# A change to a kernel

A Trainium2 kernel in Tile. Each change is traced through the code before it is run; then its result is given, and at the end why.

## The inputs

From the reference program:

~~~python
D_MODEL = 1024
BATCH = 1
SEQ = 1024
DEPTH = 1
DEC_BATCH = 8
DEC_SEQ = 4
PAST_LEN = 8192
PAGE_SIZE = 128
N_META = 16
D_FF = 2816
GLA_HEADS = 4
GLA_DK = D_MODEL // (2 * GLA_HEADS)
GLA_DV = D_MODEL // GLA_HEADS
GLA_GATE_RANK = 16
GLA_GATE_TAU = 16.0
GLA_CHUNK = 64
S5_WIDTH = D_MODEL
S5_GROUP = 16
S5_GROUPS = S5_WIDTH // S5_GROUP
S5_STATE = 64
EPS = 1e-6
IN_SPLITS = (GLA_HEADS * GLA_DK, GLA_HEADS * GLA_DK, GLA_HEADS * GLA_DV, GLA_HEADS * GLA_DV,
             GLA_GATE_RANK, S5_WIDTH, D_MODEL, D_MODEL)
IN_COLS = sum(IN_SPLITS)
kernel_name = "gla_s5_gated_hybrid_step"
F32 = jnp.float32
_first_inputs = setup_inputs
_narrow_inputs = setup_inputs
~~~

The reference program's inputs, by name, type and shape:

~~~text
x_prompt: float32 [1, 1024, 1024]
x_sample: float32 [8, 4, 1024]
state_gla: float32 [1, 8, 4, 128, 256]
state_s5_re: float32 [1, 8, 64, 64]
state_s5_im: float32 [1, 8, 64, 64]
meta_tokens: float32 [16, 1024]
norm_ffn1: float32 [1, 1024]
ffn1_w_gate: float32 [1, 1024, 2816]
ffn1_w_up: float32 [1, 1024, 2816]
ffn1_w_down: float32 [1, 2816, 1024]
norm_mix: float32 [1, 1024]
w_in: float32 [1, 1024, 6160]
gla_w_gate_up: float32 [1, 16, 512]
gla_b_gate: float32 [1, 512]
gla_norm: float32 [1, 1024]
gla_w_out: float32 [1, 1024, 1024]
s5_a_re: float32 [1, 64, 64]
s5_a_im: float32 [1, 64, 64]
s5_log_dt: float32 [1, 64]
s5_b_re: float32 [1, 64, 64, 16]
s5_b_im: float32 [1, 64, 64, 16]
s5_c_re: float32 [1, 64, 16, 64]
s5_c_im: float32 [1, 64, 16, 64]
s5_d: float32 [1, 64, 16]
s5_w_glu_a: float32 [1, 1024, 1024]
s5_w_glu_b: float32 [1, 1024, 1024]
w_out: float32 [1, 1024, 1024]
norm_ffn2: float32 [1, 1024]
ffn2_w_gate: float32 [1, 1024, 2816]
ffn2_w_up: float32 [1, 1024, 2816]
ffn2_w_down: float32 [1, 2816, 1024]
norm_final: float32 [1024]
~~~

## The kernel

This version passes the check below. Parts that the changes do not touch are left out, as marked.

~~~python
from contextlib import ExitStack
import numpy as np
import concourse.bass as bass
from concourse import mybir
from concourse.masks import make_identity
P = 128
FT, FR, I32 = mybir.dt.float32, mybir.dt.float32r, mybir.dt.int32
AF, OP = mybir.ActivationFunctionType, mybir.AluOpType
EPS = 1e-6
GATE_TAU = 16.0
QSCALE = 128 ** -0.5
MAGIC = 12582912.0
TWO_PI_HI = 6.28125
TWO_PI_LO = 0.0019353071795864769
class Ops:
    def __init__(self, nc):
        self.nc = nc
    def tt(self, out, a, b, op, eng=None):
        (eng or self.nc.vector).tensor_tensor(out=out, in0=a, in1=b, op=op)
    def mul(self, out, a, b, eng=None):
        self.tt(out, a, b, OP.mult, eng)
    def add(self, out, a, b, eng=None):
        self.tt(out, a, b, OP.add, eng)
    def sub(self, out, a, b, eng=None):
        self.tt(out, a, b, OP.subtract, eng)
    def ts(self, out, a, s1, op0, s2=None, op1=None, eng=None):
        kw = {} if op1 is None else dict(op1=op1)
        (eng or self.nc.vector).tensor_scalar(out=out, in0=a, scalar1=s1, scalar2=s2, op0=op0, **kw)
    def stt(self, out, a, s, b, op0, op1):
        self.nc.vector.scalar_tensor_tensor(out=out, in0=a, scalar=s, in1=b, op0=op0, op1=op1)
    def cmul(self, ore, oim, ar, ai, br, bi, t1, t2, engs=None):
        e1, e2 = engs or (None, None)
        self.mul(t1, ar, br, e1)
        self.mul(t2, ai, bi, e2)
        self.mul(ore, ar, bi, e1)
        self.mul(oim, ai, br, e2)
        self.add(oim, ore, oim, e2)
        self.sub(ore, t1, t2, e1)
# ... lines 39 to 69 left out
    k, th, q, wr, wi, t1, t2 = (T(n) for n in ("yk", "th", "q", "wr", "wi", "u1", "u2"))
# ... lines 71 to 89 left out
    for _ in range(3):
# ... lines 91 to 114 left out
def s5_powers(o, apr, api, L, br):
    (t1, t2) = L
    n = 1
    while n < 8:
        h = min(n, 8 - n)
        o.cmul(apr[:, n + 1:n + 1 + h], api[:, n + 1:n + 1 + h],
               apr[:, 1:1 + h], api[:, 1:1 + h],
               br(apr[:, n:n + 1], h), br(api[:, n:n + 1], h), t1[:, :h], t2[:, :h])
        n += h
        yield
class S5:
    NT = 146
    def __init__(self, ctx, tc, nc, A, ps_sm, par, ident, dram):
        self.tc, self.nc, self.A, self.ps_sm = tc, nc, A, ps_sm
        self.par, self.ident, self.dram = par, ident, dram
        self.o = Ops(nc)
        self.bp = ctx.enter_context(tc.tile_pool(name="s5base", bufs=1))
        b = self.bp
        self.apr = b.tile([P, 9, 32], FT, name="apr")
        self.api = b.tile([P, 9, 32], FT, name="api")
        self.cf = [b.tile([P, 32], FT, name=f"cf{i}") for i in range(2)]
        self.r8 = b.tile([P, 32], FT, name="r8")
        self.wp = [b.tile([P, 8, 32], FT, name=f"wp{i}") for i in range(2)]
        self.delta = b.tile([P, 16], FT, name="delta")
        self.pg = b.tile([64, 129], FT, name="pg")
        nc.sync.dma_start(self.pg, A["par2"])
        self.Ad = [dram.tile([8, 64, 64], FT, name=f"Ad{i}") for i in range(2)]
        self.kd = [dram.tile([P, 8, 16], FT, name=f"kd{i}") for i in range(8)]
        self.ub = [dram.tile([P, 8, self.NT], FT, name=f"ub{i}") for i in range(8)]
        self.yb = [dram.tile([P, 8, 138], FT, name=f"yb{i}") for i in range(8)]
    def base(self):
# ... lines 146 to 151 left out
        with self.tc.tile_pool(name="s5t", bufs=1) as tp:
            T = lambda n: tp.tile([P, 32], FT, name="a" + n)
# ... lines 154 to 156 left out
            nc.vector.tensor_copy(self.api[:, 1], d["Ei"])
            nc.gpsimd.memset(self.apr[:, 0], 1.0)
            nc.gpsimd.memset(self.api[:, 0], 0.0)
            nc.vector.tensor_copy(self.cf[0], d["cr"])
            nc.vector.tensor_copy(self.cf[1], d["ci"])
            L = [tp.tile([P, 4, 32], FT, name=f"L{i}") for i in range(2)]
            yield from s5_powers(o, self.apr, self.api, L, lambda a, h: a.to_broadcast([P, h, 32]))
            yield
            o.ts(self.r8, d["er"], 1.0, OP.add)
# ... lines 166 to 170 left out
            nc.vector.tensor_copy(w[1], d["wi"])
            src = w
            for i in range(-3, 8):
                dst = w if i < 0 else [self.wp[0][:, i], self.wp[1][:, i]]
                if i < 0 or i > 0:
                    o.mul(t1, src[0], src[0])
# ... lines 177 to 184 left out
                    o.mul(dst[1], dst[1], t1)
                else:
                    nc.vector.tensor_copy(dst[0], src[0])
                    nc.vector.tensor_copy(dst[1], src[1])
                src = dst
                yield
        with self.tc.tile_pool(name="s5t2", bufs=1) as tp:
            pg = self.pg
            def T2(n):
                one = n in ("dt",) or (n[0] == "d" and n != "den")
                return tp.tile([64, 1 if one else 64], FT, name="b" + n)
            d = yield from s5_base(o, nc, T2, pg[:, 0:64], pg[:, 64:128], pg[:, 128:129], [64, 64])
            pr = [tp.tile([64, 9, 64], FT, name=f"pr{i}") for i in range(2)]
            o.ts(pr[0][:, 1], d["Er"], 1.0, OP.add)
            nc.vector.tensor_copy(pr[1][:, 1], d["Ei"])
            L = [tp.tile([64, 4, 64], FT, name=f"LL{i}") for i in range(2)]
            yield from s5_powers(o, pr[0], pr[1], L, lambda a, h: a.to_broadcast([64, h, 64]))
            yield
            cp = [tp.tile([64, 8, 64], FT, name=f"cp{i}") for i in range(2)]
            crb, cib = (d[n][:, None, :].to_broadcast([64, 4, 64]) for n in ("cr", "ci"))
            nc.vector.tensor_copy(cp[0][:, 0], d["cr"])
            nc.vector.tensor_copy(cp[1][:, 0], d["ci"])
            for l in (1, 4):
                r = slice(l, l + 4)
                o.cmul(cp[0][:, r], cp[1][:, r], pr[0][:, r], pr[1][:, r], crb, cib, L[0], L[1])
                yield
            for i in range(2):
                for l in range(8):
                    nc.sync.dma_start(self.Ad[i][7 - l], cp[i][:, l])
            yield
    def open_pools(self, ctx, pool):
        self.tp = pool(ctx, "s5tab", bufs=2)
        self.wk = b = pool(ctx, "s5wk")
        nc, A = self.nc, self.A
        self.h0 = b.tile([P, 64, 8], FT, name="h0")
        self.xs = [b.tile([P, 32, 8], FT, name=f"xs{i}") for i in range(2)]
        self.fin = b.tile([P, 64], FT, name="fin")
        self.blk = [b.tile([P, 4, 32], FT, name=f"blk{i}") for i in range(2)]
        nc.sync.dma_start(self.h0, A["s5h0"])
        for t in self.blk:
            nc.gpsimd.memset(t, 0.0)
        self.u_done = set()
        self.toep = [self.wk.tile([P, 8, P], FT, name=f"toep{i}") for i in range(2)]
        for t in self.toep:
            nc.gpsimd.memset(t, 0.0)
        self.ust = [self.wk.tile([P, 8, self.NT], FT, name=n, bufs=2 if n == "U" else 1) for n in ("U", "ust")]
        for t in self.ust:
            nc.gpsimd.memset(t[:, 4:8, 0:8], 0.0)
            nc.gpsimd.memset(t[:, 0:4, 138:146], 0.0)
    def put_u(self, k, t0, n, ps, last):
        nc = self.nc
        st = self.ust[min(k, 1)]
        npr = min(1024, t0 + n) - t0
        c0 = 10 + t0 // 8
        nc.scalar.activation(out=st[:, :, c0:c0 + npr // 8],
                             in_=ps[:, 0:npr].rearrange("p (n s) -> p s n", s=8), func=AF.Copy)
        if last:
            smp = ps[:, npr:npr + 32].rearrange("p (n s) -> p s n", s=4)
            nc.scalar.activation(out=st[:, 0:4, 0:8], in_=smp, func=AF.Copy)
            nc.scalar.activation(out=st[:, 4:8, 138:146], in_=smp, func=AF.Copy)
            nc.scalar.activation(out=st[:, :, 8:10],
                                 in_=ps[:, npr + 32:npr + 48].rearrange("p (n s) -> p s n", s=8), func=AF.Copy)
            nc.scalar.dma_start(self.ub[k], st)
            self.u_done.add(k)
    def tables(self, k):
        nc, o, A, tp = self.nc, self.o, self.A, self.tp
        js = slice(4 * k, 4 * k + 4)
        v, g = nc.vector, nc.gpsimd
        at = [tp.tile([P, 512], FT, name=f"at{i}", bufs=1) for i in range(2)]
        bt = [tp.tile([P, 512], FT, name=f"bt{i}", bufs=1) for i in range(2)]
        for i in range(2):
            nc.sync.dma_start(at[i], self.Ad[i][:, 8 * k:8 * k + 8, :].rearrange("s g p -> s (g p)")[:, None, :]
                              .to_broadcast([8, 16, 512]))
            nc.sync.dma_start(bt[i], A[("s5bT_re", "s5bT_im")[i]][:, 512 * k:512 * k + 512][None, :, :]
                              .to_broadcast([8, 16, 512]))
        cb = [tp.tile([P, 4, 16], FT, name=f"cb{i}", bufs=1) for i in range(4)]
        for t, n in zip(cb, ("s5c_re", "s5c_im", "s5b_re", "s5b_im")):
            nc.sync.dma_start(t, A[n][:, js])
        yield
        ca = [tp.tile([P, 4, 9, 16], FT, name=f"ca{i}", bufs=1) for i in range(2)]
        t = [tp.tile([P, 4, 9, 16], FT, name=f"ct{i}", bufs=1) for i in range(2)]
# ... lines 266 to 275 left out
        u = [tp.tile([P, 4, 16], FT, name=f"bu{i}", bufs=1) for i in range(4)]
# ... lines 277 to 292 left out
        cx = tp.tile([P, 8, P], FT, name="cx")
# ... lines 294 to 300 left out
        kl = tp.tile([P, 8, 16], FT, name="kl", bufs=1)
# ... lines 302 to 304 left out
        rot = [tp.tile([P, 4, 130], FT, name=f"rot{i}") for i in range(2)]
        nc.gpsimd.memset(rot[0][:, :, 0:1], 1.0)
        nc.gpsimd.memset(rot[1][:, :, 0:1], 0.0)
        q = [tp.tile([P, 4, 9, 16], FT, name=f"ct{i}", bufs=1).rearrange("p a b c -> p (a b c)")[:, :256]
             .rearrange("p (j n) -> p j n", j=4) for i in range(2)]
# ... lines 310 to 322 left out
        bx = tp.tile([P, 8, 2, 64], FT, name="bx", bufs=1)
        bv = [bx[:, :, i, :] for i in range(2)]
        V = lambda a: a.rearrange("p (g q) -> p g q", q=64)
        for i in range(2):
            x = [tp.tile([P, 4, 9, 16], FT, name=f"ct{c}", bufs=1).rearrange("p a b c -> p (a b c)")[:, :512] for c in range(2)]
            o.mul(x[0], at[0], bt[i])
            o.mul(x[1], at[1], bt[1 - i], g)
            (o.sub, o.add)[i](bv[i], V(x[0]), V(x[1]))
            if i == 0:
                yield
        self.tab = getattr(self, "tab", {})
        self.tab[k] = (cx, bx, toep, rot)
    def loadu(self, k):
        assert k in self.u_done
        U = self.wk.tile([P, 8, self.NT], FT, name="U", bufs=2)
        ubv = self.ub[k].rearrange("(g c) s n -> s c g n", c=16)
        for s in range(8):
            self.nc.sync.dma_start(U[16 * s:16 * s + 16], ubv[s])
        self.U = getattr(self, "U", {})
        self.U[k] = U
    def states(self, k):
        nc, o, wk = self.nc, self.o, self.wk
        js = slice(4 * k, 4 * k + 4)
        v, g = nc.vector, nc.gpsimd
        cx, bx, toep, rot = self.tab.pop(k)
        U = self.U.pop(k)
        X = [wk.tile([P, 4, 138], FT, name=f"X{i}") for i in range(2)]
        d0 = wk.tile([P, 4, 130], FT, name="d0")
        nc.gpsimd.tensor_copy(d0, self.r8[:, js, None].to_broadcast([P, 4, 130]))
        nc.gpsimd.memset(d0[:, :, 0:1], 0.0)
        for b in range(4):
            px = self.ps_sm()
            for h in range(2):
                nc.tensor.matmul(px[:, h * 138:h * 138 + 138], bx[:, 2 * b + h].rearrange("p i q -> p (i q)"),
                                 U[:, 2 * b + h, 8:146], start=True, stop=True)
            for h in range(2):
                for i in range(2):
                    dst, src = X[i][64 * h:64 * h + 64, b], px[64 * i:64 * i + 64, h * 138:h * 138 + 138]
                    if h == 0 or i == 0:
                        nc.scalar.activation(out=dst, in_=src, func=AF.Copy)
                    else:
                        v.tensor_copy(dst, src)
        yield
        xr, xi = X[0][:, :, 0:130], X[1][:, :, 0:130]
        for i in range(2):
            g.tensor_copy(self.xs[i][:, js], X[i][:, :, 130:138])
        t = [wk.tile([P, 4, 130], FT, name=f"st{i}") for i in range(4)]
        o.mul(t[1], rot[1], xi, g)
        o.mul(t[0], rot[0], xr)
        o.mul(t[3], rot[1], xr, g)
        o.mul(t[2], rot[0], xi)
        yield
        G, S = (t[0], t[2]), (t[1], t[3])
        o.add(G[0], t[0], t[1])
        o.sub(G[1], t[2], t[3])
        F = lambda a: a.rearrange("p j n -> p (j n)")
        for i in range(2):
            v.tensor_tensor_scan(F(S[i]), F(d0), F(G[i]), 0.0, OP.mult, OP.add)
        yield
        HT = wk.tile([P, 8, 139], FT, name="HT", bufs=2)
        g.tensor_copy(HT[:, :, 0:8], self.h0[:, 8 * k:8 * k + 8])
        g.memset(HT[:, :, 8:9], 0.0)
        z = (xr, t[0], xi, t[2])
        o.mul(z[1], rot[1], S[1], g)
        o.mul(z[0], rot[0], S[0])
        o.mul(z[3], rot[0], S[1], g)
        o.mul(z[2], rot[1], S[0])
        HV = HT.rearrange("p (j h) n -> p h j n", h=2)
        yield
        for h in range(2):
            r = slice(64 * h, 64 * h + 64)
            o.sub(HV[0:64, h, :, 9:139], z[0][r], z[1][r])
            o.add(HV[64:128, h, :, 9:139], z[2][r], z[3][r])
        g.tensor_copy(self.fin[:, 8 * k:8 * k + 8, None], HT[:, :, 138:139])
        self.out_args = (toep, cx, HT, U)
    def outputs(self, k, dst):
        nc, wk = self.nc, self.wk
        v = nc.vector
        toep, cx, HT, U = self.out_args
        yield
        ysb = wk.tile([P, 8, 138], FT, name="ysb")
        for b in range(4):
            py = self.ps_sm()
            for h in range(2):
                q = 2 * b + h
                nc.tensor.matmul(py[:, h * 138:h * 138 + 138], toep[:, q], U[:, q, 0:138], start=True, stop=False)
                nc.tensor.matmul(py[:, h * 138:h * 138 + 138], cx[:, q], HT[:, q, 0:138], start=False, stop=True)
            nc.scalar.activation(out=ysb[:, 2 * b:2 * b + 2].rearrange("p g n -> p (g n)"), in_=py[:, :276], func=AF.Copy)
            if b == 1:
                yield
        ybv = self.yb[k].rearrange("(g c) t n -> t c g n", c=16)
        for s in range(8):
            nc.sync.dma_start(ybv[s], ysb[16 * s:16 * s + 16])
        yield
        yield
        yt = wk.tile([P, 8, 138], FT, name="ysb")
        nc.sync.dma_start(yt, self.yb[k])
        yield
        yield
        y5 = wk.tile([P, NT2], FT, name="y5")
        nc.scalar.activation(out=y5[:, 0:1024].rearrange("p (n s) -> p s n", s=8), in_=yt[:, :, 10:138], func=AF.Gelu_apprx_tanh)
        nc.scalar.activation(out=y5[:, 1024:1056].rearrange("p (n s) -> p s n", s=4), in_=yt[:, 0:4, 0:8], func=AF.Gelu_apprx_tanh)
        nc.scalar.dma_start(dst, y5)
    def finish(self):
        nc, o = self.nc, self.o
        nc.sync.dma_start(self.A["o_s5fin"], self.fin)
        q = [self.wk.tile([P, 4, w], FT, name=n).rearrange("p j n -> p (j n)")[:, :256].rearrange("p (j b) -> p j b", b=8)
             for n, w in (("st0", 130), ("st1", 130), ("st2", 130), ("st3", 130), ("X0", 138), ("X1", 138))]
        nc.sync.dma_start(q[4], self.A["s5h0p_re"])
        nc.sync.dma_start(q[5], self.A["s5h0p_im"])
        ar, ai = (x[:, 4, :, None].to_broadcast([P, 32, 8]) for x in (self.apr, self.api))
        o.cmul(q[0], q[1], ar, ai, q[4], q[5], q[2], q[3])
        for i in range(2):
            o.add(q[i], q[i], self.xs[i])
            nc.sync.dma_start(self.A["o_s5smp"][i], q[i])
CH3 = [(0, 256), (256, 384), (640, 432)]
CH2 = [(0, 256), (256, 384), (640, 416)]
NMAX = 432
NT3, NT2 = 1072, 1056
FGROUPS = [[4 * i + j for j in range(4)] for i in range(5)] + [[20, 21]]
class Weights:
    AHEAD_SPLIT, AHEAD_LOAD = 2, 4
    def __init__(self, ctx, tc, nc, src, order):
        self.nc, self.src, self.order = nc, src, order
        self.rp = ctx.enter_context(tc.tile_pool(name="wraw", bufs=2))
        self.hp = ctx.enter_context(tc.tile_pool(name="wspl", bufs=3))
        self.nl = self.ns = 0
        self.raw, self.hl = {}, {}
    def load_to(self, n):
        while self.nl <= min(n, len(self.order) - 1):
            t = self.rp.tile([P, 1024], FT, name="wr")
            self.nc.sync.dma_start(t, self.src[self.order[self.nl]])
            self.raw[self.nl] = t
            self.nl += 1
    def split_to(self, n):
        while self.ns <= min(n, len(self.order) - 1):
            self.load_to(self.ns)
            r = self.raw.pop(self.ns)
            h = self.hp.tile([P, 1024], FR, name="wh")
            l = self.hp.tile([P, 1024], FR, name="wl")
            self.nc.scalar.activation(out=h, in_=r, func=AF.Copy)
            self.nc.vector.tensor_tensor(out=l, in0=r, in1=h.bitcast(FT), op=OP.subtract)
            self.hl[self.ns] = (h, l)
            self.ns += 1
    def get(self, i, oldest=None):
        first = i if oldest is None else oldest
        self.split_to(i)
        self.split_to(first + self.AHEAD_SPLIT)
        self.load_to(first + self.AHEAD_LOAD)
        for k in [k for k in self.hl if k < first]:
            del self.hl[k]
        return self.hl[i]
def build(ctx, tc, nc, A):
    o = Ops(nc)
    v, g, act, pe = nc.vector, nc.gpsimd, nc.scalar, nc.tensor
    E = ctx.enter_context
    def pool(ctx_, name, bufs=1, side="left"):
        return ctx_.enter_context(tc.tile_pool(name=name, bufs=bufs, side=side, reuse_waits="tile"))
    cs = pool(ctx, "const")
    dram = E(tc.tile_pool(name="scratch", bufs=1, space=bass.MemoryType.DRAM))
    ps = E(tc.tile_pool(name="psum", bufs=4, space=bass.MemoryType.PSUM))
    def ps_mm():
        return ps.tile([P, 512], FT, name="mm")
    def ps_sm():
        return ps.tile([P, 512], FT, name="sm")
    par = cs.tile([P, 148], FT, name="par")
    ident = cs.tile([P, P], FT, name="ident")
    eps = cs.tile([P, 1], FT, name="eps")
    one1 = cs.tile([P, 1], FT, name="one1")
# ... lines 492 to 494 left out
    W = Weights(ctx, tc, nc, A["wst"], A["order"])
    xa = pool(ctx, "acts")
    class Sched:
        def __init__(self):
            self.gens, self.n, self.q = [], 0, []
        def later(self, d, fn):
            self.q.append((self.n + d, fn))
        def slot(self):
            self.n += 1
            due = [f for (t, f) in self.q if t <= self.n]
            self.q = [(t, f) for (t, f) in self.q if t > self.n]
            for f in due:
                f()
            for gen in list(self.gens):
                if next(gen, "end") == "end":
                    self.gens.remove(gen)
        def flush(self):
            while self.q:
                self.slot()
        def drain(self, *gens):
            while any(x in self.gens for x in gens) if gens else self.gens:
                self.slot()
        def add(self, gen, wait=0):
            if wait:
                self.later(wait, lambda: self.gens.append(gen))
            else:
                self.gens.append(gen)
            return gen
    sch = Sched()
    def new_x(ch):
        return [tuple(xa.tile([P, 8, n], FR, name=f"x{i}{c}") for i in "hl") for c, (t0, n) in enumerate(ch)]
    def split(xh, xl, t, eng=None):
        act.activation(out=xh, in_=t, func=AF.Copy)
        (eng or v).tensor_tensor(out=xl, in0=t, in1=xh.bitcast(FT), op=OP.subtract)
    def group(ws, x, n, off=0, nk=8):
        p = ps_mm()[:, :n]
        wh, wl = ws
        for k in range(nk):
            b = slice(P * (off + k), P * (off + k + 1))
            xh, xl = x[k]
            pe.matmul(p, wh[:, b], xh, start=(k == 0), stop=False)
            pe.matmul(p, wh[:, b], xl, start=False, stop=False)
            pe.matmul(p, wl[:, b], xh, start=False, stop=(k == nk - 1))
        return p
    def xk(x, c):
        return [(x[c][0][:, k], x[c][1][:, k]) for k in range(8)]
    def tiles(jobs, ch, x, head=False, pair=False):
        jobs = list(jobs)
        seq = []
        cs_ = range(len(ch))
        if head:
            a, b = jobs[:2]
            seq += [(j, c, a[0]) for j in (a, b) for c in cs_[:-1]]
            seq += [(a, cs_[-1], a[0]), (b, cs_[-1], None)]
            jobs = jobs[2:]
        if pair:
            for a, b in zip(jobs[::2], jobs[1::2]):
                seq += [(j, c, a[0]) for c in cs_ for j in (a, b)]
        else:
            seq += [(j, c, None) for j in jobs for c in cs_]
        for (i, ev), c, old in seq:
            p = group(W.get(i, old), xk(x(c), c), ch[c][1])
            ev(c, ch[c][0], ch[c][1], p)
            sch.slot()
    def rsqrt(tp, src, n, scale, rows=P):
        x, y, t = (tp.tile([P, 4], FT, name=f"rq{i}", bufs=2)[:rows, :n] for i in range(3))
        s = tp.tile([P, 4], I32, name="rqs", bufs=2)[:rows, :n]
# ... lines 562 to 565 left out
        for _ in range(3):
            if n == 1:
                o.ts(t, y, y, OP.mult, x, OP.mult)
                o.ts(y, t, 1.5, OP.add, y, OP.mult)
            else:
                o.mul(t, y, y)
                o.mul(t, t, x)
                o.stt(y, t, 1.5, y, OP.add, OP.mult)
        return y
    class Norm:
        def __init__(self, tp, ch, h, gcol, out=None):
            self.tp, self.ch, self.h, self.gcol, self.out = tp, ch, h, gcol, out
            self.acc, self.x = {}, {}
            self.done = set()
        def add(self, c, m):
            n = self.ch[c][1]
            if c not in self.acc:
                self.acc[c] = self.tp.tile([P, NMAX], FT, name="nacc", bufs=2)[:, :n]
                act.activation(out=self.acc[c], in_=self.h[c][:, m], func=AF.Square)
            else:
                q = self.tp.tile([P, NMAX], FT, name="nsq", bufs=2)[:, :n]
                act.activation(out=q, in_=self.h[c][:, m], func=AF.Square)
                o.add(self.acc[c], self.acc[c], q)
        def sums(self, c):
            n = self.ch[c][1]
            self.cuts = [min(j, n - P) for j in range(0, n, P)]
            p = ps_sm()
            for j, q in enumerate(self.cuts):
                pe.matmul(p[:, j:j + 1], self.acc[c][:, q:q + P], one1, start=True, stop=True)
            self.rs = rsqrt(self.tp, p[:, 0:len(self.cuts)], len(self.cuts), 1.0 / 1024)
        def apply(self, c):
            t0, n = self.ch[c]
            r = ps_sm()[:, :n]
            for j, q in enumerate(self.cuts):
                pe.matmul(r[:, q:q + P], self.rs[:, j:j + 1].to_broadcast([P, P]), ident, start=True, stop=True)
            if self.out is None:
                self.x[c] = tuple(xa.tile([P, 8, n], FR, name=f"x{i}{c}") for i in "hl")
            for k in range(8):
                t = self.tp.tile([P, NMAX], FT, name="at", bufs=2)[:, :n]
                o.stt(t, self.h[c][:, k], par[:, self.gcol + k:self.gcol + k + 1], r, OP.mult, OP.mult)
                if self.out is None:
                    split(self.x[c][0][:, k], self.x[c][1][:, k], t, eng=g if k % 2 else v)
                else:
                    nc.sync.dma_start(self.out[:, k, t0:t0 + n], t)
            self.done.add(c)
        def fin(self, c, d=None):
            if d is None:
                self.sums(c)
                self.apply(c)
            else:
                sch.later(d, lambda: self.sums(c))
                sch.later(d + 1, lambda: self.apply(c))
        def get(self, c):
            while c not in self.done:
                sch.slot()
            return self.x
    def ffn(i, ch, h, xget, tp, nxt, corder):
        cs_ = range(len(ch))
        for gi, fs in enumerate(FGROUPS):
            kf = len(fs)
            nm = 8 // kf
            ah, al, sg = {}, {}, {}
            def ev_gate(c, t0, n, p, f):
                sg[c, f] = tp.tile([P, NMAX], FT, name="sg", bufs=4)
                act.activation(out=sg[c, f][:, :n], in_=p, func=AF.Silu)
            def ev_up(c, t0, n, p, f):
                t = tp.tile([P, NMAX], FT, name="at", bufs=2)[:, :n]
                o.mul(t, p, sg.pop((c, f))[:, :n])
                ah[c, f] = tp.tile([P, n], FR, name=f"ah{c}{f % 4}")
                al[c, f] = tp.tile([P, n], FR, name=f"al{c}{f % 4}")
                split(ah[c, f], al[c, f], t)
            jobs = []
            for f in fs:
                jobs.append((i, lambda c, t0, n, p, f=f: ev_gate(c, t0, n, p, f)))
                jobs.append((i + 1, lambda c, t0, n, p, f=f: ev_up(c, t0, n, p, f)))
                i += 2
            tiles(jobs, ch, xget, head=gi == 0)
            last = gi == len(FGROUPS) - 1
            def down(c, m):
                n = ch[c][1]
                p = group(W.get(i + m // nm, i if last else None), [(ah[c, f], al[c, f]) for f in fs], n,
                          off=(m % nm) * kf, nk=kf)
                o.stt(h[c][:, m], p, 0.5, h[c][:, m], OP.mult, OP.add)
            if not last:
                for m in range(8):
                    for c in cs_:
                        down(c, m)
                        sch.slot()
            else:
                for c in corder:
                    for m in range(8):
                        down(c, m)
                        nxt.add(c, m)
                        sch.slot()
                    nxt.fin(c, 3)
            i += 8 // nm
        return i
    hsp = dram.tile([P, 8, NT2], FT, name="h_spill")
    s5ctx = ctx.enter_context(ExitStack())
    c1 = ExitStack()
    hp = pool(c1, "h1", side="right")
    tp = pool(c1, "f1", side="right")
    h = [hp.tile([P, 8, n], FT, name=f"h{c}") for c, (t0, n) in enumerate(CH3)]
    for q in range(4):
        nc.sync.dma_start(h[0][:, 2 * q:2 * q + 2], A["xT"][:, 2 * q:2 * q + 2, 0:CH3[0][1]])
    nc.sync.dma_start(par, A["par"])
    W.load_to(0)
    for q in range(2):
        nc.sync.dma_start(h[1][:, 4 * q:4 * q + 4], A["xT"][:, 4 * q:4 * q + 4, CH3[1][0]:CH3[2][0]])
    W.load_to(1)
    for q in range(2):
        nc.sync.dma_start(h[2][:, 4 * q:4 * q + 4], A["xT"][:, 4 * q:4 * q + 4, CH3[2][0]:])
    n1 = Norm(tp, CH3, h, 0)
    for c in range(3):
        for m in range(8):
            n1.add(c, m)
        if c == 0:
            W.split_to(0)
            n1.fin(c)
        else:
            if c == 1:
                W.split_to(1)
            n1.fin(c, 2 * c - 1)
    s5 = S5(s5ctx, tc, nc, A, ps_sm, par, ident, dram)
    sch.add(s5.base(), wait=12)
    n2 = Norm(tp, CH3, h, 8)
    wi = ffn(0, CH3, h, n1.get, tp, n2, (0, 1, 2))
    sch.drain()
    while 2 not in n2.done:
        sch.slot()
    for c, (t0, n) in enumerate(CH2):
        nc.sync.dma_start(hsp[:, :, t0:t0 + n], h[c][:, :, :n])
    c1.close()
    ga = dram.tile([8, P, NT2], FT, name="gate_a")
    gb = dram.tile([8, P, NT2], FT, name="gate_b")
    y5d = dram.tile([8, P, NT2], FT, name="y5")
    c1 = ExitStack()
    tp = pool(c1, "p2")
    s5.open_pools(c1, pool)
    def s5_chain():
        for _ in s5.tables(0):
            yield
        for k in range(8):
            s5.loadu(k)
            yield
            gens = [s5.states(k)] + ([s5.tables(k + 1)] if k < 7 else [])
            while gens:
                for x in list(gens):
                    if next(x, "end") == "end":
                        gens.remove(x)
                if gens:
                    yield
            sch.add(s5.outputs(k, y5d[k]))
    sch.add(s5_chain())
    tiles([(wi + k, lambda c, t0, n, p, k=k: s5.put_u(k, t0, n, p, c == 2)) for k in range(8)], CH3, n2.get, head=True)
    wi += 8
    def ev_gate(c, t0, n, p, dst, m):
        t = tp.tile([P, NMAX], FT, name="gt", bufs=2)[:, :n]
        act.activation(out=t, in_=p, func=AF.Sigmoid)
        nc.scalar.dma_start(dst[m, :, t0:t0 + n], t)
    x2 = [n2.x[c] for c in range(3)]
    xg = [(a[:, :, :n], b[:, :, :n]) for (a, b), (t0, n) in zip(x2, CH2)]
    tiles([(wi + 8 * q + m, lambda c, t0, n, p, d=d, m=m: ev_gate(c, t0, n, p, d, m))
           for q, d in enumerate((gb, ga)) for m in range(8)], CH2, lambda c: xg)
    wi += 16
    sch.drain()
    s5.finish()
    c1.close()
    s5ctx.close()
    ogd = dram.tile([8, P, NT2], FT, name="og")
    tpool = pool(ctx, "tmp")
    tmp = lambda name: tpool.tile([P, NMAX], FT, name=name, bufs=2)
    cg = ExitStack()
    gp = pool(cg, "glr", side="right")
    glr = gp.tile([P, NT3], FT, name="glr")
    gup = gp.tile([P, 512], FT, name="gup")
    with ExitStack() as c1:
        tp = pool(c1, "glw", side="right")
        for q in range(8):
            nc.sync.dma_start(gup[16 * q:16 * q + 16], A["gate_up"])
        glw = tp.tile([P, 8, 16], FT, name="glw")
        nc.sync.dma_start(glw, A["w_glr"])
        gl2 = tp.tile([P, 8, P], FR, name="gl2")
# ... lines 749 to 751 left out
        o.sub(wv[:, :, :, 1], src, wv[:, :, :, 0].bitcast(FT))
        for c, (t0, n) in enumerate(CH3):
            p = ps_mm()[:, :n]
            for k in range(8):
                pe.matmul(p, gl2[:, k], x2[c][0][:, k], start=(k == 0), stop=False)
                pe.matmul(p, gl2[:, k], x2[c][1][:, k], start=False, stop=(k == 7))
            act.activation(out=glr[:, t0:t0 + n], in_=p, func=AF.Copy)
            sch.slot()
    tp = pool(cg, "gla", side="right")
    t_ = lambda sh, name, dt=FT, bufs=1: tp.tile(sh, dt, name=name, bufs=bufs)
    cm = t_([P, P], "cmask", I32)
# ... lines 763 to 784 left out
    PT = [t_([P, P], f"PT{i}") for i in range(2)]
# ... lines 786 to 791 left out
    def blocks(t):
        return (t[:, 0:1024].rearrange("p (i t) -> p i t", t=P), t[:, 1024:1056].rearrange("p (i t) -> p i t", t=4))
    def prep(hd, D):
        B = t_([P, NT3], "B")
        G = t_([P, NT3], "G")
# ... lines 797 to 799 left out
        pp = []
        for c, (t0, n) in enumerate(CH3):
            r = slice(32 * c, 32 * c + 32)
            pp.append(ps_sm()[:, :n])
            pe.matmul(pp[c], gup[r, P * hd:P * hd + P], glr[r, t0:t0 + n], start=True, stop=True)
        for c, (t0, n) in enumerate(CH3):
            act.activation(out=B[:, t0:t0 + n], in_=pp[c], func=AF.Abs, bias=bg)
            o.ts(G[:, t0:t0 + n], pp[c], bg, OP.add, 0.0, OP.min)
# ... lines 808 to 823 left out
        G = t_([P, NT3], "G")
# ... lines 825 to 831 left out
        G = t_([P, NT3], "G")
# ... lines 833 to 839 left out
    def win(i):
        t = P * i if i < 8 else NT3 - P
        c = max(c for c in range(3) if CH3[c][0] <= t)
        return c, t - CH3[c][0], t
    def gla(hd, D):
        qc, kc, qi, kd = D["E"]
# ... lines 846 to 849 left out
        def A_(i):
            c, q, t = win(i)
            r = slice(t, t + P)
            p = ps_sm()
            pe.matmul(p[:, 0:P], kc[:, r], qc[:, r], start=True, stop=True)
            pe.transpose(p[:, P:2 * P], kd[:, r], ident)
            if i < 8:
                pt = PT[i % 2]
                v.copy_predicated(pt, cm, p[:, 0:P])
            else:
                pt = PTs
                v.copy_predicated(pt, sm, p[:, 80:112])
            kt = t_([P, P], "kt", bufs=2) if i < 8 else t_([P, P], "kt8")
            act.activation(out=kt, in_=p[:, P:2 * P], func=AF.Copy)
            st["pt", i], st["kt", i] = pt, kt
        def norm_rows(p, rows):
            sq = t_([P, 256], "sq")
            ss = t_([P, 1], "ss", bufs=2)
            act.activation(out=sq[:rows], in_=p, func=AF.Square, accum_out=ss[:rows])
            rs = rsqrt(tp, ss[:rows], 1, 1.0 / 256, rows)
            on = t_([P, 256], "on", bufs=2)
            act.activation(out=on[:rows], in_=p, func=AF.Copy, scale=rs)
            return on
        def B_(i):
            c, q, t = win(i)
            p = ps_sm()
            S = st["S"]
# ... lines 877 to 886 left out
        def C_(i):
            on = st.pop(("on", i))
            n = P if i < 8 else 32
            t = P * i
            sr = D["sr"]
            p = ps_sm()
            for e in range(2):
                pe.transpose(p[:, e * n:e * n + n], on[:n, P * e:P * e + P], ident[:n, :n])
            f = t_([P, 2, P], "ogf", bufs=2)[:, :, :n]
            for e in range(2):
                o.stt(f[:, e], p[:, e * n:e * n + n], par[:, 16 + 2 * hd + e:17 + 2 * hd + e], sr[:, e, t:t + n], OP.mult, OP.mult)
            nc.sync.dma_start(ogd[2 * hd:2 * hd + 2, :, t:t + n].rearrange("e p t -> p e t"), f)
# ... lines 899 to 907 left out
        S = t_([P, 256], "S", bufs=2)
# ... lines 909 to 946 left out
    def window(hd, wi, prev):
        D = {}
# ... lines 949 to 969 left out
        def ev_k(c, t0, n, p):
            for e in (kc, kd):
                o.mul(e[:, t0:t0 + n], p, e[:, t0:t0 + n])
        def ev_q(c, t0, n, p):
            for e in (qc, qi):
                o.stt(e[:, t0:t0 + n], p, QSCALE, e[:, t0:t0 + n], OP.mult, OP.mult)
        tiles([(wi + 2, ev_k), (wi + 3, ev_q)], CH3, lambda c: x2)
        if prev is not None:
            sch.drain(prev)
        sr = t_([P, 2, NT2], "sr")
        D["sr"] = sr
        gen = sch.add(gla(hd, D), wait=2)
        def ev_r(c, t0, n, p, e):
            t = tmp("ta")[:, :n]
            act.activation(out=t, in_=p, func=AF.Sigmoid)
            o.mul(sr[:, e, t0:t0 + n], p, t)
        tiles([(wi + 4 + e, lambda c, t0, n, p, e=e: ev_r(c, t0, n, p, e)) for e in range(2)], CH2, lambda c: xg,
              pair=hd == 3)
        return wi + 6, gen
    gen = None
    for hd in range(4):
        wi, gen = window(hd, wi, gen)
    s5d = dram.tile([8, P, NT2], FT, name="s5o")
    y5 = new_x(CH2)
    q = 0
    for c, (t0, n) in enumerate(CH2):
        m = 1024 // n
        for k0 in range(0, 8, m):
            s = t_([P, NT3], f"E{q % 4 + 1}a")[:, :m * n].rearrange("p (k t) -> p k t", t=n)
            q += 1
            nc.sync.dma_start(s, y5d[k0:k0 + m, :, t0:t0 + n].rearrange("k p t -> p k t"))
            for k in range(m):
                split(y5[c][0][:, k0 + k], y5[c][1][:, k0 + k], s[:, k])
    sgb, zb = {}, {}
    seq = [(m, c) for m in range(8) for c in range(3)]
    def load_z(j):
        if j < len(seq):
            m, c = seq[j]
            t0, n = CH2[c]
            zb[m, c] = tmp("tb")[:, :n]
            nc.sync.dma_start(zb[m, c], gb[m, :, t0:t0 + n])
    def ev_b(c, t0, n, p, m):
        t = tmp("ta")[:, :n]
        act.activation(out=t, in_=p, func=AF.Sigmoid)
        o.mul(t, t, zb.pop((m, c)))
        load_z(3 * m + c + 2)
        sgb[m, c] = t
    def ev_a(c, t0, n, p, m):
        t = sgb.pop((m, c))
        o.mul(t, p, t)
        nc.sync.dma_start(s5d[m, :, t0:t0 + n], t)
    def glu(ms):
        tiles([(wi + 2 * m + e, lambda c, t0, n, p, m=m, ev=ev: ev(c, t0, n, p, m))
               for m in ms for e, ev in enumerate((ev_b, ev_a))], CH2, lambda c: y5, pair=True)
    load_z(0)
    load_z(1)
    glu(range(3))
    sch.drain()
    cg.close()
    ch2 = ExitStack()
    h2 = pool(ch2, "h2", side="right")
    h = [h2.tile([P, 8, CH2[c][1]], FT, name=f"g{c}") for c in range(2)]
    cm_ = ExitStack()
    mp = pool(cm_, "mrg", side="right")
    og = [tuple(mp.tile([P, 8, n], FR, name=f"o{i}{c}") for i in "hl") for c, (t0, n) in enumerate(CH2)]
    def load_og():
        st = []
        for c, (t0, n) in enumerate(CH2):
            for k0 in range(0, 8, 2):
                s = mp.tile([P, 2, NMAX], FT, name="ogs", bufs=3)[:, :, :n]
                nc.sync.dma_start(s, ogd[k0:k0 + 2, :, t0:t0 + n].rearrange("k p t -> p k t"))
                st.append((c, k0, s))
                if len(st) > 2:
                    c_, k_, s_ = st.pop(0)
                    for k in range(2):
# ... lines 1045 to 1050 left out
        for c in range(2):
            t0, n = CH2[c]
            nc.sync.dma_start(h[c], hsp[:, :, t0:t0 + n])
            yield
    sch.add(load_og())
    glu(range(3, 8))
    wi += 16
    sch.drain()
    mg = new_x(CH2)
    ld = {}
    def load_m(j):
        if j < len(seq):
            m, c = seq[j]
            t0, n = CH2[c]
            a, b = tmp("ta")[:, :n], tmp("tb")[:, :n]
            nc.sync.dma_start(a, ga[m, :, t0:t0 + n])
            nc.sync.dma_start(b, s5d[m, :, t0:t0 + n])
            ld[m, c] = (a, b)
    def ev_m(c, t0, n, p, m):
        a, b = ld.pop((m, c))
        t = mp.tile([P, NMAX], FT, name="mt", bufs=2)[:, :n]
        o.mul(t, p, a)
        o.add(t, t, b)
        load_m(3 * m + c + 2)
        split(mg[c][0][:, m], mg[c][1][:, m], t)
    load_m(0)
    load_m(1)
    tiles([(wi + m, lambda c, t0, n, p, m=m: ev_m(c, t0, n, p, m)) for m in range(8)], CH2, lambda c: og)
    wi += 8
    cm_.close()
    tp = pool(ch2, "f2", side="right")
    h.append(tp.tile([P, 8, CH2[2][1]], FT, name="g2"))
    nc.sync.dma_start(h[2], hsp[:, :, CH2[2][0]:])
    n3 = Norm(tp, CH2, h, 24)
    def w_out(m, c, j):
        p = group(W.get(j), xk(mg, c), CH2[c][1])
        o.add(h[c][:, m], p, h[c][:, m])
        n3.add(c, m)
        sch.slot()
    for m in range(8):
        for c in range(2):
            w_out(m, c, wi + m)
    n3.fin(0, 1)
    n3.fin(1, 3)
    for m in range(8):
        w_out(m, 2, wi + 8 + m)
    n3.fin(2, 3)
    wi += 16
    n4 = Norm(tp, CH2, h, 32, out=A["o_y"])
    wi = ffn(wi, CH2, h, n3.get, tp, n4, (2, 1, 0))
    sch.flush()
    assert wi == len(A["order"])
    ch2.close()
def _pair(x):
    r = x.shape[2:]
    y = x.reshape((32, 2, 64) + r).transpose((1, 2, 0) + tuple(range(3, 3 + len(r))))
    return np.ascontiguousarray(y.reshape((128, 32) + r))
def _mtiles(w):
    n = w.shape[1] // P
    return w.reshape(8, P, n, P).transpose(2, 1, 0, 3).reshape(n, P, 1024)
def _ffn_tiles(wg, wu, wd):
    g, u = _mtiles(wg), _mtiles(wu)
    d = wd.reshape(22, P, 8, P)
    out = []
    for fs in FGROUPS:
        for f in fs:
            out += [g[f], u[f]]
        nm = 8 // len(fs)
        for m in range(0, 8, nm):
            out.append(d[fs[0]:fs[-1] + 1, :, m:m + nm].transpose(1, 2, 0, 3).reshape(P, 1024))
    return out
def _arrays(x):
    x = {k: np.asarray(v) for k, v in x.items()}
    one = {k: v[0] for k, v in x.items()}
    w_in = one["w_in"]
    q, k, v, r, gl, u, ga, gb = np.split(w_in, np.cumsum([512, 512, 1024, 1024, 16, 1024, 1024]), axis=1)
    t = _ffn_tiles(one["ffn1_w_gate"], one["ffn1_w_up"], one["ffn1_w_down"])
    t += list(_mtiles(u)) + list(_mtiles(gb)) + list(_mtiles(ga))
    vt = v.reshape(2, 4, P, 4, 256).transpose(3, 0, 2, 1, 4).reshape(4, 2, P, 1024)
    kt, qt, rt = _mtiles(k), _mtiles(q), _mtiles(r)
    for h in range(4):
        t += [vt[h, 0], vt[h, 1], kt[h], qt[h], rt[2 * h], rt[2 * h + 1]]
    at, bt = _mtiles(one["s5_w_glu_a"]), _mtiles(one["s5_w_glu_b"])
    for m in range(8):
        t += [bt[m], at[m]]
    t += list(_mtiles(one["gla_w_out"])) + list(_mtiles(one["w_out"]))
    n_o = len(t)
    t += _ffn_tiles(one["ffn2_w_gate"], one["ffn2_w_up"], one["ffn2_w_down"])
    order = list(range(n_o)) + list(range(n_o - 8, n_o)) + list(range(n_o, len(t)))
    tok = np.concatenate([x["x_prompt"][0], x["x_sample"].reshape(32, 1024), x["meta_tokens"]], 0)
    fm = lambda a: a.reshape(8, P).T
    par = np.concatenate([
        fm(one["norm_ffn1"]), fm(one["norm_mix"]), fm(one["gla_norm"]), fm(one["norm_ffn2"]), fm(x["norm_final"]),
        one["gla_b_gate"].reshape(4, P).T, fm(one["s5_d"].reshape(-1)),
        _pair(one["s5_a_re"]), _pair(one["s5_a_im"]), _pair(np.repeat(one["s5_log_dt"][:, None], 64, 1))], 1)
    sr, si = one["state_s5_re"], one["state_s5_im"]
    arrays = dict(
        wst=np.stack(t), xT=tok.T.reshape(8, P, NT3).transpose(1, 0, 2), par=par,
# ... lines 1149 to 1156 left out
        s5h0p_re=_pair(sr.transpose(1, 2, 0)), s5h0p_im=_pair(si.transpose(1, 2, 0)))
    return {k: np.ascontiguousarray(a) for k, a in arrays.items()}, order
_OUTS = dict(o_y=(P, 8, NT2), o_s5fin=(P, 64), o_s5smp=(2, P, 32, 8), o_glap=(4, P, 256), o_glas=(4, P, 8, 256))
def _results(o):
    y = o["o_y"].transpose(2, 1, 0).reshape(NT2, 1024)
    f = o["o_s5fin"]
    s = o["o_s5smp"].reshape(2, 2, 64, 32, 8).transpose(0, 4, 3, 1, 2).reshape(2, 1, 8, 64, 64)
    return (y[None, :1024], y[1024:].reshape(8, 4, 1024), o["o_glap"][None, None],
            f[:64].T[None, None], f[64:].T[None, None],
            o["o_glas"].transpose(2, 0, 1, 3)[None], s[0], s[1])
def kernel(**inputs):
# ... lines 1168 to 1170 left out
    nc = _bacc.Bacc("TRN2", target_bir_lowering=False, num_devices=1)
    ins, order = _arrays(inputs)
    arrays, A = {}, {"order": order}
    for name, a in ins.items():
        arrays[name] = a
        A[name] = nc.dram_tensor(name, a.shape, mybir.dt.from_np(a.dtype), kind="ExternalInput").ap()
    for name, shape in _OUTS.items():
        A[name] = nc.dram_tensor(name, shape, FT, kind="ExternalOutput").ap()
    with _tile.TileContext(nc) as tc, ExitStack() as ctx:
        ctx.enter_context(tc.manual_schedule())
        build(ctx, tc, nc, A)
    r = _run(nc, [arrays], core_ids=[0])
    return tuple(np.ascontiguousarray(a) for a in _results(r.results[0]))
~~~

## The check

Each version is built for the chip and then run in the instruction-level simulator with its race detector on. The run must end, and the outputs must be finite and agree with the reference within bounds. A version can fail by a data race, a semaphore race, a deadlock, NaN or inf, wrong values, a read of memory that it has not written, or a refusal by the build. The simulator fills memory that was never written with NaN and refuses most reads of bytes that still belong to an earlier tile. Tile gives a tile its slot at its first write; tiles of one tag take their slots in the order in which the code first writes them, while other ready work may be reordered; a deadlock over slots is found when the kernel is built. The race detector takes semaphore waits and drains, with what follows from them, as order. Queue order serves between TensorE's matmuls and transposes, except in the row-tile case below; on another engine it does not order a compute instruction's write after an earlier compute instruction's read, whatever the distance. It also counts as data races, when nothing orders them, two engines on one PSUM bank and 32-partition quadrant, reads included; two matmuls from different row tiles of one tiling mode into one bank and quadrant; and two Pool instructions in which different Q7 cores both read or both write the same 16 partitions, the cores being counted from each operand's start partition. A wait on an engine's compute instruction covers its earlier compute instructions. Most reads of SBUF or PSUM bytes last written under another tensor's name are refused, padding included.

## Change 1, to the kernel above

~~~diff
--- before.py
+++ after.py
@@ -212,6 +212,13 @@
                 for l in range(8):
                     nc.sync.dma_start(self.Ad[i][7 - l], cp[i][:, l])
             yield
+    def open_u(self, ctx, pool):
+        self.up = pool(ctx, "s5u")
+        self.u_done = set()
+        self.ust = [self.up.tile([P, 8, self.NT], FT, name=n, bufs=2 if n == "U" else 1) for n in ("U", "ust")]
+        for t in self.ust:
+            self.nc.gpsimd.memset(t[:, 4:8, 0:8], 0.0)
+            self.nc.gpsimd.memset(t[:, 0:4, 138:146], 0.0)
     def open_pools(self, ctx, pool):
         self.tp = pool(ctx, "s5tab", bufs=2)
         self.wk = b = pool(ctx, "s5wk")
@@ -223,14 +230,9 @@
         nc.sync.dma_start(self.h0, A["s5h0"])
         for t in self.blk:
             nc.gpsimd.memset(t, 0.0)
-        self.u_done = set()
         self.toep = [self.wk.tile([P, 8, P], FT, name=f"toep{i}") for i in range(2)]
         for t in self.toep:
             nc.gpsimd.memset(t, 0.0)
-        self.ust = [self.wk.tile([P, 8, self.NT], FT, name=n, bufs=2 if n == "U" else 1) for n in ("U", "ust")]
-        for t in self.ust:
-            nc.gpsimd.memset(t[:, 4:8, 0:8], 0.0)
-            nc.gpsimd.memset(t[:, 0:4, 138:146], 0.0)
     def put_u(self, k, t0, n, ps, last):
         nc = self.nc
         st = self.ust[min(k, 1)]
@@ -334,7 +336,7 @@
         self.tab[k] = (cx, bx, toep, rot)
     def loadu(self, k):
         assert k in self.u_done
-        U = self.wk.tile([P, 8, self.NT], FT, name="U", bufs=2)
+        U = self.up.tile([P, 8, self.NT], FT, name="U", bufs=2)
         ubv = self.ub[k].rearrange("(g c) s n -> s c g n", c=16)
         for s in range(8):
             self.nc.sync.dma_start(U[16 * s:16 * s + 16], ubv[s])
@@ -439,7 +441,7 @@
 CH2 = [(0, 256), (256, 384), (640, 416)]
 NMAX = 432
 NT3, NT2 = 1072, 1056
-FGROUPS = [[4 * i + j for j in range(4)] for i in range(5)] + [[20, 21]]
+FGROUPS = [[0, 1]] + [[4 * i + j + 2 for j in range(4)] for i in range(5)]
 class Weights:
     AHEAD_SPLIT, AHEAD_LOAD = 2, 4
     def __init__(self, ctx, tc, nc, src, order):
@@ -575,7 +577,7 @@
     class Norm:
         def __init__(self, tp, ch, h, gcol, out=None):
             self.tp, self.ch, self.h, self.gcol, self.out = tp, ch, h, gcol, out
-            self.acc, self.x = {}, {}
+            self.acc, self.x, self.pend = {}, {}, None
             self.done = set()
         def add(self, c, m):
             n = self.ch[c][1]
@@ -583,10 +585,16 @@
                 self.acc[c] = self.tp.tile([P, NMAX], FT, name="nacc", bufs=2)[:, :n]
                 act.activation(out=self.acc[c], in_=self.h[c][:, m], func=AF.Square)
             else:
+                self.lag()
                 q = self.tp.tile([P, NMAX], FT, name="nsq", bufs=2)[:, :n]
                 act.activation(out=q, in_=self.h[c][:, m], func=AF.Square)
-                o.add(self.acc[c], self.acc[c], q)
+                self.pend = (self.acc[c], q)
+        def lag(self):
+            if self.pend is not None:
+                o.add(self.pend[0], self.pend[0], self.pend[1])
+                self.pend = None
         def sums(self, c):
+            self.lag()
             n = self.ch[c][1]
             self.cuts = [min(j, n - P) for j in range(0, n, P)]
             p = ps_sm()
@@ -601,7 +609,7 @@
             if self.out is None:
                 self.x[c] = tuple(xa.tile([P, 8, n], FR, name=f"x{i}{c}") for i in "hl")
             for k in range(8):
-                t = self.tp.tile([P, NMAX], FT, name="at", bufs=2)[:, :n]
+                t = self.tp.tile([P, NMAX], FT, name="at", bufs=3)[:, :n]
                 o.stt(t, self.h[c][:, k], par[:, self.gcol + k:self.gcol + k + 1], r, OP.mult, OP.mult)
                 if self.out is None:
                     split(self.x[c][0][:, k], self.x[c][1][:, k], t, eng=g if k % 2 else v)
@@ -629,10 +637,10 @@
                 sg[c, f] = tp.tile([P, NMAX], FT, name="sg", bufs=4)
                 act.activation(out=sg[c, f][:, :n], in_=p, func=AF.Silu)
             def ev_up(c, t0, n, p, f):
-                t = tp.tile([P, NMAX], FT, name="at", bufs=2)[:, :n]
+                t = tp.tile([P, NMAX], FT, name="at", bufs=3)[:, :n]
                 o.mul(t, p, sg.pop((c, f))[:, :n])
-                ah[c, f] = tp.tile([P, n], FR, name=f"ah{c}{f % 4}")
-                al[c, f] = tp.tile([P, n], FR, name=f"al{c}{f % 4}")
+                ah[c, f] = tp.tile([P, n], FR, name=f"ah{c}{fs.index(f)}")
+                al[c, f] = tp.tile([P, n], FR, name=f"al{c}{fs.index(f)}")
                 split(ah[c, f], al[c, f], t)
             jobs = []
             for f in fs:
@@ -641,23 +649,30 @@
                 i += 2
             tiles(jobs, ch, xget, head=gi == 0)
             last = gi == len(FGROUPS) - 1
-            def down(c, m):
+            def down(c, m, i):
                 n = ch[c][1]
-                p = group(W.get(i + m // nm, i if last else None), [(ah[c, f], al[c, f]) for f in fs], n,
+                p = group(W.get(i + m // nm), [(ah[c, f], al[c, f]) for f in fs], n,
                           off=(m % nm) * kf, nk=kf)
                 o.stt(h[c][:, m], p, 0.5, h[c][:, m], OP.mult, OP.add)
             if not last:
                 for m in range(8):
                     for c in cs_:
-                        down(c, m)
+                        down(c, m, i)
                         sch.slot()
             else:
-                for c in corder:
-                    for m in range(8):
-                        down(c, m)
+                for m in range(8):
+                    for c in corder[:2]:
+                        down(c, m, i)
                         nxt.add(c, m)
                         sch.slot()
-                    nxt.fin(c, 3)
+                i += 8 // nm
+                for c, d in zip(corder, (1, 3)):
+                    nxt.fin(c, d)
+                for m in range(8):
+                    down(corder[2], m, i)
+                    nxt.add(corder[2], m)
+                    sch.slot()
+                nxt.fin(corder[2], 2)
             i += 8 // nm
         return i
     hsp = dram.tile([P, 8, NT2], FT, name="h_spill")
@@ -690,11 +705,11 @@
     sch.add(s5.base(), wait=12)
     n2 = Norm(tp, CH3, h, 8)
     wi = ffn(0, CH3, h, n1.get, tp, n2, (0, 1, 2))
-    sch.drain()
-    while 2 not in n2.done:
-        sch.slot()
+    s5.open_u(s5ctx, pool)
     for c, (t0, n) in enumerate(CH2):
         nc.sync.dma_start(hsp[:, :, t0:t0 + n], h[c][:, :, :n])
+    u_jobs = [(wi + k, lambda c, t0, n, p, k=k: s5.put_u(k, t0, n, p, c == 2)) for k in range(8)]
+    tiles(u_jobs[:2], CH3, n2.get, head=True)
     c1.close()
     ga = dram.tile([8, P, NT2], FT, name="gate_a")
     gb = dram.tile([8, P, NT2], FT, name="gate_b")
@@ -703,21 +718,25 @@
     tp = pool(c1, "p2")
     s5.open_pools(c1, pool)
     def s5_chain():
-        for _ in s5.tables(0):
+        for _, _y in enumerate(s5.tables(0)):
             yield
+            if _ == 4:
+                s5.loadu(0)
         for k in range(8):
-            s5.loadu(k)
-            yield
             gens = [s5.states(k)] + ([s5.tables(k + 1)] if k < 7 else [])
+            n = 0
             while gens:
                 for x in list(gens):
                     if next(x, "end") == "end":
                         gens.remove(x)
+                n += 1
+                if n == 4 and k < 7:
+                    s5.loadu(k + 1)
                 if gens:
                     yield
             sch.add(s5.outputs(k, y5d[k]))
     sch.add(s5_chain())
-    tiles([(wi + k, lambda c, t0, n, p, k=k: s5.put_u(k, t0, n, p, c == 2)) for k in range(8)], CH3, n2.get, head=True)
+    tiles(u_jobs[2:], CH3, n2.get)
     wi += 8
     def ev_gate(c, t0, n, p, dst, m):
         t = tp.tile([P, NMAX], FT, name="gt", bufs=2)[:, :n]
@@ -1125,6 +1144,7 @@
     w_in = one["w_in"]
     q, k, v, r, gl, u, ga, gb = np.split(w_in, np.cumsum([512, 512, 1024, 1024, 16, 1024, 1024]), axis=1)
     t = _ffn_tiles(one["ffn1_w_gate"], one["ffn1_w_up"], one["ffn1_w_down"])
+    n1 = len(t)
     t += list(_mtiles(u)) + list(_mtiles(gb)) + list(_mtiles(ga))
     vt = v.reshape(2, 4, P, 4, 256).transpose(3, 0, 2, 1, 4).reshape(4, 2, P, 1024)
     kt, qt, rt = _mtiles(k), _mtiles(q), _mtiles(r)
@@ -1136,7 +1156,9 @@
     t += list(_mtiles(one["gla_w_out"])) + list(_mtiles(one["w_out"]))
     n_o = len(t)
     t += _ffn_tiles(one["ffn2_w_gate"], one["ffn2_w_up"], one["ffn2_w_down"])
-    order = list(range(n_o)) + list(range(n_o - 8, n_o)) + list(range(n_o, len(t)))
+    n_f = n_o + n1
+    order = (list(range(n1)) + list(range(n1 - 4, n_o)) + list(range(n_o - 8, n_o))
+             + list(range(n_o, n_f)) + list(range(n_f - 4, n_f)))
     tok = np.concatenate([x["x_prompt"][0], x["x_sample"].reshape(32, 1024), x["meta_tokens"]], 0)
     fm = lambda a: a.reshape(8, P).T
     par = np.concatenate([
~~~

### Trace

1. The hunks in order.
- `open_u` is new: pool `s5u`, tags `U` (2 slots) and `ust` (1 slot), `u_done`, four Pool memsets.
- `open_pools` loses those lines. `loadu` draws `U` from `self.up`.
- `FGROUPS` becomes one pair followed by five quads.
- `Norm` gets `pend` and `lag`. Tag `at` goes from 2 to 3 slots.
- `ah`/`al` tags use `fs.index(f)`.
- The last FFN group does chunks `corder[:2]` interleaved, then reads its weights again for `corder[2]`.
- The main code drops `sch.drain()` and the wait on `n2.done`, and runs `u_jobs[:2]` before `c1.close()`.
- `s5_chain` prefetches U and loses one yield per k.
- `order` repeats four tiles per FFN.

2. Weight indices. The pair needs 4 gate/up tiles and 2 down tiles (nm = 4). Each quad needs 8 + 4 (nm = 2). Total 6 + 60 = 66 = n1. `ffn` adds 4 for the first pass of the last group and `i += 8 // nm` adds 4 again, so 70 positions. `order` is 0..65, then 62..65, then 66 onward, which agrees. FFN2 ends with `range(n_f - 4, n_f)`, and n_f = len(t). `_ffn_tiles` slices `d[fs[0]:fs[-1]+1]`, contiguous for [2..5] through [18..21]. The final assert holds.

3. Weight slots. `W.get(i + m // nm)` keeps first, first+1 and first+2 split, which is 3 slots. At the head, `get(b, a)` asks for b while a is oldest, within the same three. After `u_jobs[:2]` the last get has first = b, and `u_jobs[2:]` continues at wi+2. No deleted entry is requested.

4. Tags `ah`/`al`. `fs.index(f)` gives 0,1 in the pair and 0..3 in the quads. With f % 4, the quad [2..5] would also give four distinct numbers. Group g+1 first writes these after every `down` of group g is in the code. Shapes per c are unchanged.

5. Is any square lost by `lag`? For interleaved chunks 0,1: `add(1,7)` first flushes (acc0, q), then pends (acc1, q). `add(2,0)` creates acc2 without flushing, and `sums(0)` flushes acc1. `sums(1)` comes two slots later with acc1 complete. The final `sums(2)` flushes acc2's last term. In n1, `add(2,1)` flushes chunk 1. A pended `nsq` tile is read before the next is created, so 2 slots suffice. Every term is added once, before its sum.

6. Does `nacc` deadlock? It has 2 slots, and `add(corder[2], 0)` writes acc2 on ScalarE before `sums(corder[0])` reads acc0 in code. The ScalarE write waits for the TensorE sums of acc0. Those need acc0's last add, flushed at `add(1,7)`, plus an `sm` bank whose readers are older. Nothing queued between them needs ScalarE work behind acc2. The cycle does not form; `w_out` with `n3.fin(0, 1)` has this very geometry, now only with the flush of acc1 inside.

7. Can `self.cuts`/`self.rs` be mixed up? `fin(·,1)` gives sums at +1 and apply at +2; `fin(·,3)` gives +3 and +4. Eight slots pass before the last `fin(·,2)`. No two intervals overlap.

8. Is `base` finished at `open_u`? It starts at slot 12. The FFN gives 132 gate/up slots and 144 down slots. `base` shows 11 loop yields, 3 per power routine and a few more; `s5_base` is partly left out. More than 260 yields is implausible from the printed shape, so its left-side pools are closed and `s5u` stacks cleanly on `s5base`.

9. Space while `h1`, `f1` and `s5u` coexist, in bytes: constants about 1184 (some lines unseen), wraw 8192, wspl 24576, acts 68608, s5base about 5344, h1 34304, f1 scratch 11 × 1728 = 19008, ah/al 34304, rsqrt 256. Sum 195776. `s5u` is 3 × 4672 = 14016, giving 209792 against about 212,800. That fits by about 3,000. `s5t2` has 10752 of named tiles plus 256 per temporary; about 17,000 are free, room for about 24 temporaries. `s5_base` is left out, but seven names are printed there and 14 more of 256 bytes are used. FFN2 totals about 196 KB (decimal), which fits too.

10. Are `h` and `n2.x` still correct? The spill DMAs follow the last `down`, and `apply` only reads h. `u_jobs[:2]` calls `n2.get` for 0, 1 and 2, so all applies are in the code before `c1.close()`. k = 0 and k = 1 write separate tiles `ust[0]` and `ust[1]`. The memsets plus `put_u` cover columns 0:8, 8:10, 10:138 and 138:146 for all s, so no NaN byte goes to `ub`.

11. `loadu` timing. `loadu(0)` runs at the fifth yield of `tables(0)`; `tables` is partly left out with two yields printed, so the number is not decided here. If fewer than five existed, `self.U.pop` would fail at once. `states` has 4 yields, hence 5 trips, so n = 4 always occurs for k < 7. `loadu(1)` runs several slots after the chain starts, when u_jobs 1 is long done. u job k+1 ends at slot 3k, and the chain needs at least 4 slots per k, so the assert holds.

12. Rotation of `U`. Say iteration k begins (n = 1) in slot s. `outputs(k-1)` joins behind the chain: s+1 captures `out_args`, s+2 issues b = 0,1, s+3 issues b = 2,3. `loadu(k+1)` is at n = 4, slot s+3, just before b = 2,3 in code. It takes the slot of U(k-1), so its DMA waits for those matmuls. Their operands HT, cx, toep and U were all produced by older code, and no weight load lies between. The sync queue is held briefly, without a cycle. `self.out_args` is replaced at n = 5, after its capture.

13. `toep` does not rotate: two persistent tiles, presumably chosen by parity. Does `tables(k+1)` write it before `outputs(k-1)` finishes reading at s+3? With the lost yield, the write must come in the fifth step of `tables` or later; before, the fourth was enough. The write lines are left out. They follow cx and kl, and need a DRAM round trip through `kd` after several computed stages, so a late step is probable. The step-5 use of `loadu(0)` also suggests many yields. This remains the open risk; if it failed, values would be wrong.

14. Pool closing: `c1` closes s5wk, s5tab and p2, then `s5ctx` closes s5u and s5base. That is the correct stack order. The moved Pool memsets start at partition 0 over all 128, so each core stays on its own partitions.

15. Weighing. No printed line gives a certain fault. The riskiest new access is the reuse of the U(k-1) slot by `loadu(k+1)`, closed by `bufs=2` with a release that waits for the matmuls in `outputs`. The unseen `toep` step and the narrow space stay as possibilities. The forecast is a pass.

Verdict before the run: it passes the check (chance of passing: 77 in 100).

### Result

The version deadlocked.

~~~text
DeadlockException: Deadlock detected!
Tile ysb_11187 (needed by I-11193, InstActivation from kernel.py::412) is waiting for a slot of tag 'ysb' (without tag= or offset=, a tile's tag is its name) of pool 's5wk' (bufs=1); all of that tag's slots are held by ysb_11157.
Tile wr_11204 (needed by I-11205, InstDMACopy from kernel.py::456) is waiting for a slot of tag 'wr' (without tag= or offset=, a tile's tag is its name) of pool 'wraw' (bufs=2); all of that tag's slots are held by wr_10950, wr_11094.
If the tiles on a line above must be live at the same time, raise bufs= for their tag or give some of them another tag.
  line 1201, in kernel: with _tile.TileContext(nc) as tc, ExitStack() as ctx:
~~~

## Trying a fix

The message says that the ScalarE copy into `ysb_11187`, in `outputs`, waits for the only `ysb` slot, held by `ysb_11157`. The last `states(7)` runs without `tables`: five calls, so four yields now that the change drops the `yield` after `loadu`. If `outputs(6)` is added in slot s, `outputs(7)` is added in s+4 and copies into `ysb` in s+6. The Gelu reads of `yt`, the same tag, come in s+7, behind that copy on ScalarE: a cycle. The `wr` tiles likely wait for splits queued behind it. Since the trace got past `U.pop(0)`, `tables` has at least five yields, so earlier k keep five slots. The repair must give k = 7 a fifth; a second `ysb` buffer would spend SBUF.

~~~diff
--- before.py
+++ after.py
@@ -733,5 +733,5 @@
                 if n == 4 and k < 7:
                     s5.loadu(k + 1)
-                if gens:
+                if gens or n < 6:
                     yield
             sch.add(s5.outputs(k, y5d[k]))
~~~

With five slots, `outputs(7)` copies into `ysb` in s+7, where `outputs(6)` stands earlier in the list and has issued its Gelu reads first. For k < 7, n ends at six or more, so nothing there moves; the prefetch at n = 4 stays. No memory is added. Scheduling got through the tables before k = 7. What remains is the unseen `toep` write of trace step 13 and any value or race fault that the deadlock hid. Chance of passing: 80 in 100.

The patched version passed the check.

The pass confirms that one more slot before `outputs(7)` removes the cycle; the patched version was not run on a chip. The patch cures the fault and gives up only that slot: the prefetch and the dropped `yield` for k < 7 stay. Removing one of the two adjacent `yield`s after the `yt` load would also bring the Gelu to s+6, ahead of the copy, but no run tested it.

## Why change 1 failed

The deciding rule is the code's: `ysb` has `bufs=1`, and, as the deadlock bears out, the Gelu that frees the slot, itself on ScalarE, is not taken ahead of a waiting ScalarE copy that the code issues first. So that Gelu must be issued before the next generator's copy. The `yield` after `s5.loadu(k)` protected this. With it the copy of `outputs(7)` came in s+7 as well, and `outputs(6)`, earlier in `gens`, issued its Gelu first.

On a chip. The build stops while the instructions are being ordered, so no program exists and nothing reaches a chip.

The trace in hindsight. No step visited the `ysb` tag. Step 12 placed `outputs(k-1)` on slots s+1 to s+3 and stopped at b = 2,3, following only `U`; its "The sync queue is held briefly, without a cycle" holds for that load alone. Carrying the count on to `yt` and its Gelu would have met the next generator's copy. Step 11 counted "4 yields, hence 5 trips" but applied it only to k < 7, leaving out the shortest iteration. Step 15 was false: its "No printed line gives a certain fault" passed over the printed yields of `states` and `outputs` and the one-slot `ysb`, and it named the `U` slot as the riskiest reuse.

Step 13 saw the lost yield, yet tested it only on `toep` and left that as a risk. The patch leaves the steps of k < 7 where they were, and the patched version shows no such fault. The doubt in step 11 about a fifth yield is settled as well: the build went past `self.U.pop`.

To carry over. When a yield is removed from interleaved generators that share the slots of a tag, recount the distance between successive generators in the shortest iteration (here k = 7, without `tables`), and check that no reader that must free a slot for the next generator's first write waits behind that write, in the same engine's queue or through other waits.
